# A change to a kernel

A Trainium2 kernel in raw Bass. Each change is traced through the code before it is run; then its result is given, and at the end why.

## The inputs

From the reference program:

~~~python
D_MODEL = 1024
BATCH = 1
SEQ = 512
DEPTH = 1
D_MIX = D_MODEL
D_LRU = D_MIX // 2
LRU_HEADS = 8
LRU_HEAD_DIM = D_LRU // LRU_HEADS
CONV_WIDTH = 4
LRU_C = 8.0
D_FOURIER = D_MIX - D_LRU
FOURIER_GROUPS = 4
FOURIER_GROUP_DIM = D_FOURIER // FOURIER_GROUPS
D_IN_PROJ = 2 * D_LRU + D_FOURIER
N_EXPERTS = 16
CAPACITY_FACTOR = 2
D_FF_EXPERT = 2 * D_MODEL
EPS = 1e-6
CHUNK = 64
LEFT_CHUNKS = 8
BAND_CHUNKS = LEFT_CHUNKS + 1
BAND = BAND_CHUNKS * CHUNK
N_HEADS = 8
HEAD_DIM = 64
ATTN_WIDTH = N_HEADS * HEAD_DIM
MAX_REL = 128
N_REL = CHUNK + MAX_REL
ATTN_SCALE = 1.0 / math.sqrt(HEAD_DIM)
NEG_INF = -1e30
SSM_WIDTH = 512
SSM_GROUP = 16
SSM_GROUPS = SSM_WIDTH // SSM_GROUP
SSM_STATE = 64
DT_MIN = 0.001
DT_MAX = 0.1
NORM_EPS = 1e-6
IN_COLS = 4 * ATTN_WIDTH + 2 * SSM_WIDTH + 2 * D_MODEL
SPLITS = list(np.cumsum([ATTN_WIDTH, ATTN_WIDTH, ATTN_WIDTH, ATTN_WIDTH, SSM_WIDTH, SSM_WIDTH, D_MODEL])[:])
_drawn_inputs = setup_inputs
def setup_inputs(seed=0):
    out = dict(first_inputs(seed))
    for name, value in second_inputs(seed + 1).items():
        if name != "x":
            out[name + "_2"] = value
    return out
def setup_inputs(seed=0):
    import zlib
    import numpy as np
    out = dict(_drawn_inputs(seed))
    spreads = {}
    factors = {'norm1_g': 3.136,
     'conv_b': 2.914,
     'lru_ba_f': 8.0,
     'lru_bx_f': 8.0,
     'lru_ba_b': 8.0,
     'lru_bx_b': 8.0,
     'norm2_g': 3.665,
     'normf_g': 2.712,
     'norm_gain_2': 8.0,
     'rel_bias_2': 8.0,
     'ssm_a_re_2': 64.0,
     'ssm_a_im_2': 64.0,
     'ssm_log_dt_2': 64.0,
     'ssm_b_re_2': 64.0,
     'ssm_b_im_2': 64.0,
     'ssm_c_re_2': 64.0,
     'ssm_c_im_2': 64.0,
     'b_glu_2': 53.947,
     'gate_bias_2': 40.359,
     'final_gain_2': 7.792}
    for name, (base, spread) in spreads.items():
        noise = np.random.default_rng([zlib.crc32(name.encode()), seed]).standard_normal(out[name].shape)
        drawn = base * np.exp(spread * noise) if base else spread * noise
        out[name] = __import__('jax').numpy.asarray(drawn.astype(out[name].dtype))
    for name, factor in factors.items():
        out[name] = (out[name] * factor).astype(out[name].dtype)
    return out
~~~

## The kernel

This version passes the check below. Parts that the changes do not touch are left out, as marked.

~~~python
from contextlib import ExitStack
import numpy as np
import concourse.bass as bass
from concourse import mybir
f32, f32r = mybir.dt.float32, mybir.dt.float32r
ALU = mybir.AluOpType
ACT = mybir.ActivationFunctionType
AX = mybir.AxisListType.X
P = 128
S = 512
D = 1024
TT = S // P
KT = D // P
LRU = D // 2
CT = LRU // P
CONV = 4
CONV_LEFT = CONV // 2
NE = 16
CAP = 2 * S // NE
FF = 2 * D
EPS = 1e-6
GELU_C = 0.7978845608028654
GELU_A = 0.044715
LRU_C = 8.0
HEADS, DH = 8, 64
NREL, CHUNK = 192, 64
SCALE = DH ** -0.5
REL = 256
GRP, SG, NS = 32, 16, 64
T8 = P // SG
NCH = S // T8
GP = GRP // 2
CGP = GP // CT
CG = 2 * CGP
TWO_PI = 2 * np.pi
PI_HI = 6.28125
PI_MID = float(np.float32(np.round((TWO_PI - PI_HI) * 2 ** 20) / 2 ** 20))
PI_LO = float(np.float32(TWO_PI - PI_HI - PI_MID))
ROUND = 1.5 * 2 ** 23
SBUF = 53200
UNIT = 2048
RING = 12
RING2 = 3
B1_UNITS = 13
WIDE = 2 * UNIT
E_UNITS = 12
WIDE_RING = RING // 2
EARLY = 3
MOE_END = B1_UNITS + NE * E_UNITS
COLS = [("g1", KT), ("g2", KT), ("gb2", KT), ("conv_w", CONV * CT), ("conv_b", CT),
        ("bias_lru", 4 * CT), ("lam", 2 * CT), ("b_glu", KT), ("gate_b", 2 * KT),
        ("a_re", GP), ("a_im", GP), ("log_dt", GP), ("skip", CT), ("rb_far", HEADS),
        ("w_router", KT * 2 * NE), ("g2w", KT)]
COL, NCOLS = {}, 0
for _name, _w in COLS:
    COL[_name] = NCOLS
    NCOLS += _w
NCST = 3 * P + CAP + CG
class Jobs:
    def __init__(self, bank_full, unit_used):
        self.bank_full, self.unit_used = bank_full, unit_used
        self.uses, self.told, self.of, self.turn = [0] * 8, [0] * 8, {}, 0
    def add(self, name, bank=None, unit=None):
        if bank is None:
            bank = self.turn
            self.turn = (self.turn + 1) % 8
        if unit is None:
            self.told[bank] += 1
            end = (self.bank_full[bank], self.told[bank])
        else:
            end = (self.unit_used, unit + 1)
        self.of[name] = (bank, self.uses[bank], end)
        self.uses[bank] += 1
    def bank(self, name):
        return self.of[name][0]
    def before(self, name):
        return self.of[name][1]
    def end(self, name):
        return self.of[name][2]
def build(nc, x, cols_d, cst_d, wbd_d, w_in, dft_s, w_out, w_gate, w_up, w_down, gf_d, w_in2, relp,
          bc_d, w_glu, w_ao, w_so, w_out2, gfin_d, out, u_dram, y_dram, x_dram):
    with ExitStack() as ctx:
        base = (nc.sbuf_base + 31) // 32 * 32
        ends = {}
        def area(name, off, *shape, parts=P, dtype=f32):
            n = int(np.prod(shape))
            assert off >= 0 and off + n <= SBUF, (name, off + n)
            ends[name] = off + -(-n // 8) * 8
            v = nc.alloc_sbuf_tensor_at(name, [P, n], dtype, offset=base + 4 * off)[0:parts, :]
            if len(shape) == 1:
                return v
            letters = "abcd"[:len(shape)]
            return v.rearrange(f"p ({' '.join(letters)}) -> p {' '.join(letters)}",
                               **dict(zip(letters[1:], shape[1:])))
        def area_r(name, off, *shape):
            return area(name, off, *shape, dtype=f32r)
        def flat(v):
            return v.rearrange("p a b -> p (a b)")
        ring = [area(f"ring{s}", s * UNIT, UNIT) for s in range(RING)]
        ring_r = [area_r(f"ring{s}_r", s * UNIT, UNIT) for s in range(RING)]
        wide = [area(f"wide{s}", s * WIDE, WIDE) for s in range(WIDE_RING)]
# ... lines 102 to 112 left out
        Z = ends["kneg"]
        ident, dft, slotrow = cst[:, 0:P], cst[:, P:3 * P], cst[:, 3 * P:3 * P + CAP]
        group_of = cst[:, 3 * P + CAP:NCST]
        def col(name, i=0, n=1):
            return cols[:, COL[name] + i:COL[name] + i + n]
# ... lines 118 to 137 left out
        eo = area("eo", ends["actT"], 512)
        score = area("score", ends["xg"], S, parts=NE)
        top = area("top", ends["score"], 8, parts=NE)
        taken = area("taken", ends["top"], S, parts=NE)
        rank = area("rank", ends["taken"], S, parts=NE)
        ones = area("ones", ends["rank"], S, parts=NE)
        logT = area("logT", ends["ones"], P)
        assert ends["logT"] <= ends["eo"]
        early = [area(f"early{i}", ends["eo"] + i * WIDE, WIDE) for i in range(EARLY - 1)]
        early.append(area(f"early{EARLY - 1}", ends["nrm"], WIDE))
        qT = area("qT", 0, CT, S)
        kT = area("kT", (RING2 + 3) * UNIT, CT, S)
        v_s = area("v_s", ends["kT"], TT, LRU)
        zaT = area("zaT", ends["v_s"], CT, S)
        zsT = area("zsT", ends["zaT"], CT, S)
        gaT = area("gaT", ends["zsT"], KT, S)
        assert ends["gaT"] <= RING * UNIT
        hi_b2 = [ring_r[RING2 + 1 + i] for i in range(2)]
        att = area("att", RING * UNIT, TT, S)
        relb = area("relb", ends["att"], HEADS, REL)
        assert ends["relb"] <= ends["xres"]
        pT = area("pT", Z, 10 * P)
        gfin = area("gfin", Z, D)
        rotc = area("rotc", ends["pT"], GP, NCH)
        rots = area("rots", ends["rotc"], GP, NCH)
        mag8 = area("mag8", ends["rots"], GP)
        pw_re = area("pw_re", ends["mag8"], GP, T8 + 1)
# ... lines 165 to 169 left out
        ubuf = area("ubuf", ends["uT"], CG, NCH)
        ybuf = area("ybuf", ends["ubuf"], CG, NCH)
        hbd = area("hbd", ends["ybuf"], 2, CGP, 2, NCH)
        tmp = area("tmp", ends["hbd"], 2, 512)
        wext = area("wext", ends["tmp"], 2, CGP, P)
        wc = area("wc", ends["wext"], 2, CGP, (T8 + 1) * SG)
        st = area("st", ends["wc"], 2, CGP, P)
        kbd = area("kbd", ends["st"], T8 + 1, P)
        gsT = area("gsT", ends["tmp"], KT, S)
        gfb = area("gfb", ends["tmp"], D)
        prep = area("prep", ends["wext"], 24, GP)
        prot = area("prot", ends["prep"], 2, GP, NCH // 2)
        assert ends["gsT"] <= ends["kbd"] and ends["prot"] <= ends["kbd"] and ends["gfb"] <= ends["wext"]
        za_hi = area_r("za_hi", ends["pT"], CT, S)
        y_hi = area_r("y_hi", ends["za_hi"], CT, S)
        ga_hi = area_r("ga_hi", ends["pT"], KT, S)
        ys_hi = area_r("ys_hi", ends["bbd"], CT, S)
        za_lo, y_lo, ys_lo, ga_lo = (area_r(f"{n}_lo", ends[n] - w * S, w, S)
                                     for n, w in (("zaT", CT), ("qT", CT), ("kT", CT), ("gaT", KT)))
        assert ends["ga_hi"] <= ends["bbd"]
        yT = qT
        ysT = kT
        bank = [ctx.enter_context(nc.psum_tensor(f"bank{b}", [P, 512], f32)) for b in range(8)]
        def sem(name):
            return ctx.enter_context(nc.semaphore(name))
        ring_full = [sem(f"ring_full{s}") for s in range(RING)]
        wide_full = [sem(f"wide_full{s}") for s in range(WIDE_RING)]
        early_in = [sem(f"early_in{i}") for i in range(EARLY)]
        unit_used = sem("unit_used")
        w_hi, w_lo = sem("w_hi"), sem("w_lo")
        hi_ready, lo_ready = sem("hi_ready"), sem("lo_ready")
        x_saved, x_back = sem("x_saved"), sem("x_back")
        bank_full = [sem(f"bank_full{b}") for b in range(8)]
        bank_read = [sem(f"bank_read{b}") for b in range(8)]
        x_in = [sem(f"x_in{t}") for t in range(TT)]
        cols_in, cst_in, gf_in, rel_in = sem("cols_in"), sem("cst_in"), sem("gf_in"), sem("rel_in")
        bc_in, gfin_in = sem("bc_in"), sem("gfin_in")
        dve_step, act_step, pool_step = sem("dve_step"), sem("act_step"), sem("pool_step")
        square_sum, root_mean, normed = sem("square_sum"), sem("root_mean"), sem("normed")
        pad_zero, halves, lam_ln, k_ready = (
            sem("pad_zero"), sem("halves"), sem("lam_ln"), sem("k_ready"))
        conv_ready, acts_ready, m2_ready, root_ready, lru_done = (
            sem("conv_ready"), sem("acts_ready"), sem("m2_ready"), sem("root_ready"), sem("lru_done"))
        gelu_in, gelu_tanh, gt_free = sem("gelu_in"), sem("gelu_tanh"), sem("gt_free")
        soft_in, soft_exp, aff_ready, pos_ready = (
            sem("soft_in"), sem("soft_exp"), sem("aff_ready"), sem("pos_ready"))
# ... lines 216 to 226 left out
        jobs = Jobs(bank_full, unit_used)
# ... lines 228 to 232 left out
        W_LRU = 5
# ... lines 234 to 254 left out
        EU = [3, 2, 2, 1, 1, 2, 2, 3]
        EF = [3, 1, 1, 1, 1, 2, 2, 2]
# ... lines 257 to 261 left out
        M = MOE_END
# ... lines 263 to 267 left out
        GELU_STEP = 2 * CT + 2
        STEPS = 12
        for i in range(STEPS):
# ... lines 271 to 283 left out
            if i % 2 == 0 and i < 2 * CT:
                for name in ("st_re", "st_im"):
                    jobs.add(f"{name}_{i // 2}")
            if i % 2 == 1 and i < 2 * CT:
                jobs.add(f"state{i // 2}")
                jobs.add(f"near{i // 2}")
        last_units = [("ao", 0), ("glu", 0), ("glu", 4), ("ao", 4), ("so", 0), ("so", 4)]
        for u, (what, n0) in enumerate(last_units):
            for n in range(n0, n0 + 4):
                jobs.add(f"{what}{n}", unit=M + 20 + u if n == n0 + 3 else None)
        for o in range(8):
            jobs.add(f"fin{o}", unit=M + 29 if o == 7 else None)
        def full(eng, name):
            eng.wait_ge(*jobs.end(name))
        def was_read(eng, name):
            eng.wait_ge(bank_read[jobs.bank(name)], jobs.before(name) + 1)
        def read(name, ins):
            ins.then_inc(bank_read[jobs.bank(name)], 1)
        def slot_of(unit):
            return unit % RING if unit < MOE_END else 1 + (unit - MOE_END) % RING2
        def moe_slot(n):
            assert n < WIDE_RING or n >= WIDE_RING + EARLY
            return (1 + (n if n < WIDE_RING else n - EARLY)) % WIDE_RING
        in_ring = [n for n in range(NE * E_UNITS) if n < WIDE_RING or n >= WIDE_RING + EARLY]
        last_of = {moe_slot(n): B1_UNITS + n for n in in_ring}
        loads_b1 = [sum(u % RING == s for u in range(B1_UNITS)) for s in range(RING)]
        loads_e0 = [sum(moe_slot(n) == s for n in in_ring if n < E_UNITS) for s in range(WIDE_RING)]
        def loaded(eng, unit):
            s = slot_of(unit)
            if unit < MOE_END:
                n = unit // RING + 1
            else:
                n = loads_b1[s] + (unit - MOE_END) // RING2 + 1
            eng.wait_ge(ring_full[s], 16 * n)
        def view(unit, inner):
            return ring[slot_of(unit)].rearrange("p (k n) -> p k n", n=inner)
# ... lines 320 to 324 left out
        def hi_of(unit):
            if unit >= M:
                return hi_b2[(unit - M) % 2]
            if unit in in_units:
                return ring_r[RING - 2 + in_units.index(unit) % 2]
            return hi_dft[unit - 7] if unit < 9 else hi_b1[(unit - 9) % 2]
        def high_stands(eng, tile):
            eng.wait_ge(hi_ready, split_tiles.index(tile) + 1)
        def both_stand(eng, tile):
            if tile in jobs.of:
                was_read(eng, tile)
            else:
                eng.wait_ge(lo_ready, in_sbuf.index(tile) + 1)
        def view_r(v, inner):
            return v.rearrange("p (k n) -> p k n", n=inner)
        def both(unit, inner):
            return view_r(hi_of(unit), inner), view_r(ring_r[slot_of(unit)], inner)
        block = ctx.enter_context(nc.Block())
        @block.sync
        def _(sp):
            def load(unit, src, inner):
                s = slot_of(unit)
                if unit >= MOE_END:
                    v = unit - MOE_END
                    last = last_of[s // 2] if v < RING2 else unit - RING2
                    sp.wait_ge(unit_used, last + 1)
                elif unit >= RING:
                    sp.wait_ge(unit_used, unit - RING + 1)
                sp.dma_start(view(unit, inner), src).then_inc(ring_full[s], 16)
            for t in range(TT):
                sp.dma_start(xres[:, t, :], x[t * P:(t + 1) * P, :]).then_inc(x_in[t], 16)
            w_in_k = w_in.rearrange("(k p) n -> p k n", p=P)
            for i, c in enumerate((0, 1, 4, 5, 2, 3)):
# ... lines 358 to 362 left out
            w_out_m = w_out.rearrange("(m p) n -> p m n", p=P)
            for u, m in enumerate((4, 6, 0, 2)):
                if u in (1, 2):
                    sp.wait_ge(unit_used, in_units[3 + u] + 1)
                if u == 3:
                    sp.wait_ge(unit_used, 9)
                load(9 + u, w_out_m[:, m:m + 2, :], D)
            def load_expert(e, m, dst, arrived):
                if m < KT:
                    w, j = (w_gate, w_up)[m % 2], m // 2
                    src = w[bass.ds(e, 1), 2 * j * P:(2 * j + 2) * P, :].rearrange("a (p i) n -> p (a i n)", i=2)
                else:
                    j = m - KT
                    src = w_down[bass.ds(e, 1), 4 * j * P:(4 * j + 4) * P, :].rearrange("a (p i) n -> p (a i n)", i=4)
                sp.dma_start(dst, src).then_inc(arrived, 16)
            for n in range(2 * E_UNITS):
                e, m = n // E_UNITS, n % E_UNITS
                if WIDE_RING <= n < WIDE_RING + EARLY:
                    i = n - WIDE_RING
                    if i == 0:
                        sp.wait_ge(unit_used, B1_UNITS)
                    elif i == EARLY - 1:
                        sp.wait_ge(*jobs.end("logitT"))
                    load_expert(e, m, early[i], early_in[i])
                    continue
                s = moe_slot(n)
                if n < WIDE_RING:
                    former = 2 * s + 1 if s else B1_UNITS - 1
                elif n < 2 * WIDE_RING + EARLY:
                    former = B1_UNITS + n - WIDE_RING - EARLY
                else:
                    former = B1_UNITS + n - WIDE_RING
                sp.wait_ge(unit_used, former + 1)
                load_expert(e, m, wide[s], wide_full[s])
            with sp.Fori(2, NE) as e:
                for m in range(E_UNITS):
                    s = moe_slot(2 * E_UNITS + m)
                    sp.wait_ge(unit_used, e * E_UNITS + (B1_UNITS + m - WIDE_RING + 1))
                    load_expert(e, m, wide[s], wide_full[s])
            w2 = w_in2.rearrange("(k p) n -> p k n", p=P)
            order = [8, 9, 0, 1, 2, 3, 4, 5, 6, 7, 10, 11] + list(range(12, 20))
            for u, c in enumerate(order):
                load(MOE_END + u, w2[:, :, 256 * c:256 * c + 256], 256)
                if u == RING2 - 1:
                    for t in range(TT):
                        sp.wait_ge(between, t + 1)
                        sp.dma_start(x_dram[t * P:(t + 1) * P, :], xres[:, t, :]).then_inc(x_saved, 16)
            sp.wait_ge(x_saved, 16 * TT)
            sp.wait_ge(*jobs.end(f"pv{HEADS - 1}"))
            sp.dma_start(xres, x_dram.rearrange("(t p) n -> p t n", p=P)).then_inc(x_back, 16)
            k_ao, k_glu, k_so = (w.rearrange("(k p) n -> p k n", p=P) for w in (w_ao, w_glu, w_so))
            for u, (k_w, c) in enumerate(((k_ao, 0), (k_glu, 512), (k_glu, 0), (k_ao, 512), (k_so, 0), (k_so, 512))):
                load(MOE_END + 20 + u, k_w[:, :, c:c + 512], 512)
            for i in range(4):
                load(MOE_END + 26 + i, w_out2.rearrange("(m p) n -> p m n", p=P)[:, 2 * i:2 * i + 2, :], D)
            for t in range(TT):
                sp.wait_ge(final_ready, t + 1)
                sp.dma_start(out[t * P:(t + 1) * P, :], xres[:, t, :]).then_inc(stored, 16)
            sp.wait_ge(stored, 16 * TT)
        @block.tensor
        def _(pe):
            def start(name, **kw):
                b = jobs.bank(name)
                if jobs.before(name):
                    pe.wait_ge(bank_read[b], jobs.before(name))
                return bank[b]
            def finish(name, ins):
                who, _ = jobs.end(name)
                ins.then_inc(who, 1)
            def transposes(prefix, ready0):
                for t in range(TT):
                    pe.wait_ge(normed, ready0 + t + 1)
                    for k in range(KT):
                        b = start(f"{prefix}{k}") if t == 0 else bank[k]
                        last = pe.transpose(b[:, t * P:(t + 1) * P], nrm[:, t, k * P:(k + 1) * P], ident)
                        if t == TT - 1:
                            finish(f"{prefix}{k}", last)
            def split(unit):
                pe.wait_ge(w_lo, split_units.index(unit) + 1)
            def product(dst, a, b, first, last):
                pe.matmul(dst, a[0], b[1], start=first, stop=False)
                pe.matmul(dst, a[1], b[0], start=False, stop=False)
                return pe.matmul(dst, a[0], b[0], start=False, stop=last)
            def project(name, w, c0, rows, kn, tiles=None):
                if tiles is None:
                    b = start(name)
                for k in range(kn):
                    if tiles is not None:
                        both_stand(pe, f"{tiles}{k}")
                        if k == 0:
                            b = start(name)
                    last = product(b[:, :], [v[:, k, c0:c0 + P] for v in w], [v[:, k, :] for v in rows],
                                   k == 0, k == kn - 1)
                finish(name, last)
            def out_project(prefix, rows, unit0, ms, rows_ready):
                for u, m0 in enumerate(ms):
# ... lines 459 to 472 left out
                    if not tail:
                        last.then_inc(unit_used, 1)
            pe.wait_ge(cst_in, 16)
            transposes("xT", 0)
            for what, n in order_b1:
# ... lines 478 to 501 left out
                else:
# ... lines 503 to 508 left out
                    for i in range(2):
# ... lines 510 to 515 left out
                        if i == 0 and n == CT - 1:
                            last.then_inc(unit_used, 1)
                    finish(f"mix{n}", last)
            out_project("out", (mix_hi, mix_lo), 9, (4, 6, 0, 2),
# ... lines 520 to 523 left out
            for k in range(KT):
                was_read(pe, f"h2T{k}")
                for t in range(TT):
                    last = pe.matmul(b[32 * t:32 * t + 32, 0:P], wr[:, k, :], hT[:, k, t * P:(t + 1) * P],
                                     start=(k == 0), stop=(k == KT - 1))
            finish("logitT", last)
            was_read(pe, "logitT")
            b = start("logits")
            finish("logits", pe.transpose(b[:, 0:P], logT, ident))
            pe.wait_ge(aff_ready, 1)
            b = start("scoreT")
            for t in range(TT):
                last = pe.transpose(b[0:NE, t * P:(t + 1) * P], aff[:, t, 0:NE], ident)
            finish("scoreT", last)
            pe.wait_ge(pos_ready, 1)
            b = start("posT")
            for t in range(TT):
                last = pe.transpose(b[:, t * NE:(t + 1) * NE], rank[:, t * P:(t + 1) * P], ident[0:NE, 0:NE])
            finish("posT", last)
            def expert(e, first):
                def bank_free(b, n):
                    pe.wait_ge(bank_read[b], e * EU[b] + (moe_uses[b] + n))
                def arrived(m):
                    if first and WIDE_RING <= m < WIDE_RING + EARLY:
                        pe.wait_ge(early_in[m - WIDE_RING], 16)
                        return early[m - WIDE_RING]
                    s = moe_slot(m if first else E_UNITS + m)
                    if first:
                        pe.wait_ge(wide_full[s], 16 * (1 if m < WIDE_RING else loads_e0[s]))
                    else:
                        pe.wait_ge(wide_full[s], e * 32 + 16 * (loads_e0[s] - 2 + m // WIDE_RING + 1))
                    return wide[s]
                pe.wait_ge(sel_ready, 2 * e + 1)
                bank_free(0, 0)
                for t in range(TT):
                    for q in range(2):
                        last = pe.matmul(bank[0][CAP * q:CAP * q + CAP, :], sel[:, t, :],
                                         nrm[:, t, 512 * q:512 * q + 512], start=(t == 0), stop=(t == TT - 1))
                last.then_inc(bank_full[0], 1)
                pe.wait_ge(sel_ready, 2 * e + 2)
                bank_free(7, 0)
# ... lines 565 to 575 left out
                for m in range(KT):
                    w = arrived(m).rearrange("p (i n) -> p i n", i=2)
                    for i in range(2):
                        k = 2 * (m // 2) + i
                        for q in range(4):
                            o = 64 * (q % 2)
                            last = pe.matmul(bank[1 + 2 * (m % 2) + q // 2][o:o + 64, :], xinT[:, k, :],
                                             w[:, i, q * 512:(q + 1) * 512], start=(k == 0), stop=(k == KT - 1))
                    last.then_inc(unit_used, 1)
                for b in range(2):
                    pe.wait_ge(act_ready, 2 * e + (b + 1))
# ... lines 587 to 593 left out
                for j in range(4):
                    w = arrived(KT + j).rearrange("p (i n) -> p i n", i=4)
                    for i in range(4):
                        at = 64 * (j % 2)
                        for n in range(2):
                            last = pe.matmul(bank[7][64 * n:64 * n + 64, :], actT[:, j // 2 * 4 + i, at:at + 64],
                                             w[:, i, n * 512:n * 512 + 512], start=(j == 0 and i == 0),
                                             stop=(j == 3 and i == 3))
                    last.then_inc(unit_used, 1)
                for o, b in enumerate((0, 7, 1, 2, 3, 4, 5, 6)):
                    t, n = o // 2, o % 2
                    if o == 0:
                        bank_free(7, 2)
                    bank_free(b, EU[b] - 1)
                    pe.matmul(bank[b][:, :], gselT[64 * n:64 * n + 64, t, :], eo[64 * n:64 * n + 64, :],
                              start=True, stop=True).then_inc(bank_full[b], 1)
            expert(0, True)
            with pe.Fori(1, NE) as e:
                expert(e, False)
            transposes("yT", 2 * TT)
            h_both = (hT_hi, hT_lo)
            for n in range(12):
                unit = M + n // 2
                if n % 2 == 0:
                    split(unit)
                project(f"proj{n}", both(unit, 256), (n % 2) * P, h_both, KT, None if n else "yT")
            for u in range(2):
                split(M + 6 + u)
# ... lines 622 to 633 left out
            def head_scores(h):
                r = 64 * (h % 2)
                for q in range(TT):
                    b = start(f"score{h}_{q}")
                    nk = (q + 1) * P
                    finish(f"score{h}_{q}", pe.matmul(b[:, 0:nk], qT[r:r + 64, h // 2, q * P:(q + 1) * P],
                                                      kT[r:r + 64, h // 2, 0:nk], start=True, stop=True))
# ... lines 641 to 660 left out
            def ssm_tables(c):
                pe.wait_ge(wext_ready, c + 1)
                for i, name in enumerate(("st_re", "st_im")):
                    b = start(f"{name}_{c}")
                    for g in range(CGP):
                        last = pe.transpose(b[:, g * P:(g + 1) * P], wext[:, i, g, 0:P], ident)
                    finish(f"{name}_{c}", last)
            def ssm_lags(c):
                pe.wait_ge(bbd_ready, 1)
                pe.wait_ge(wc_ready, c + 1)
                b = start(f"lags_{c}")
                for ri in range(2):
                    for g in range(CGP):
                        last = pe.matmul(b[32 * g:32 * g + 32, 0:P], bbd[:, ri, c * CGP + g, :], wc[:, ri, g, 0:P],
                                         start=(ri == 0), stop=(ri == 1))
                finish(f"lags_{c}", last)
# ... lines 677 to 696 left out
            def ssm_out(c):
                pe.wait_ge(states_ready, c + 1)
                b = start(f"ssm{c}")
                for g in range(CGP):
                    for ri in range(2):
                        last = pe.matmul(b[:, g * P:(g + 1) * P], wc[:, ri, g, SG:SG + P],
                                         hbd[:, ri, g, :, :].rearrange("p a b -> p (a b)"),
                                         start=(ri == 0), stop=(ri == 1))
                finish(f"ssm{c}", last)
# ... lines 706 to 730 left out
        def _(act_e):
            steps = [0]
            def link(ins):
                steps[0] += 1
                ins.then_inc(act_step, 1)
                act_e.wait_ge(act_step, steps[0])
            act_e.dma_start(cst, cst_d).then_inc(cst_in, 16)
            act_e.dma_start(cols, cols_d).then_inc(cols_in, 16)
            def squares(n0, first=None):
                for t in range(TT):
                    if first is not None:
                        first(t)
                    act_e.activation(nrm[:, t, :], xres[:, t, :], ACT.Square,
                                     accum_out=stat[:, n0 + t:n0 + t + 1]).then_inc(square_sum, 1)
            def scaled(prefix, gain):
                for k in range(KT):
                    full(act_e, f"{prefix}{k}")
                    read(f"{prefix}{k}", act_e.activation(hT[:, k, :], bank[k][:, :], ACT.Copy, scale=col(gain, k)))
            def scaled_hi(prefix, gain):
                for k in range(KT):
                    full(act_e, f"{prefix}{k}")
                    tile_hi(hT_hi[:, k, :], bank[k][:, :], scale=col(gain, k))
            def copy_out(name, dst, src=None):
                full(act_e, name)
                read(name, act_e.activation(dst, bank[jobs.bank(name)][:, :] if src is None else src, ACT.Copy))
            def weights_hi(unit):
                loaded(act_e, unit)
                if unit == 9:
                    act_e.wait_ge(gt_free, CT)
                elif unit == 8:
                    act_e.wait_ge(unit_used, 5)
                elif unit in in_units[2:]:
                    act_e.wait_ge(unit_used, in_units[in_units.index(unit) - 2] + 1)
                elif unit in (M, M + 1):
                    s = RING2 + 1 + unit - M
                    act_e.wait_ge(unit_used, last_of[s // 2] + 1)
                elif unit > 1 and unit not in (7, 10):
                    act_e.wait_ge(unit_used, unit - 1)
                act_e.activation(hi_of(unit), ring[slot_of(unit)], ACT.Copy).then_inc(w_hi, 1)
            def tile_hi(dst, src, **kw):
                act_e.activation(dst, src, ACT.Copy, **kw).then_inc(hi_ready, 1)
            squares(0, lambda t: act_e.wait_ge(x_in[t], 16))
            act_e.wait_ge(cols_in, 16)
            weights_hi(0)
# ... lines 775 to 780 left out
            def project_out(n):
                copy_out(f"in{n}", lrux[:, n, CONV_LEFT:CONV_LEFT + S] if n < CT else mixT[:, n if n < 8 else n - 8, :])
# ... lines 783 to 799 left out
            def roots_of(c):
                for d in range(2):
                    act_e.wait_ge(m2_ready, 2 * c + d + 1)
                    act_e.activation(gt[:, d, 3, :], gt[:, d, 3, :], ACT.Sqrt).then_inc(root_ready, 1)
            def mix_out(g):
                full(act_e, f"mix{g}")
                tile_hi(mix_hi[:, CT + g, :], bank[jobs.bank(f"mix{g}")][:, :])
            def gelu_tanhs(c):
                act_e.wait_ge(gelu_in, c + 1)
                act_e.activation(lrux[:, c, 0:S], lrux[:, c, 0:S], ACT.Tanh, scale=GELU_C).then_inc(gelu_tanh, 1)
# ... lines 810 to 873 left out
            with act_e.Fori(0, NE) as e:
                def filled(b, n):
                    act_e.wait_ge(bank_full[b], e * EF[b] + (moe_told[b] + n + 1))
# ... lines 877 to 879 left out
                act_e.activation(flat(gselT), bank[7][:, :], ACT.Copy).then_inc(bank_read[7], 1)
                act_e.wait_ge(unit_used, e * E_UNITS + (B1_UNITS + KT - 1))
                for b in range(2):
                    act_e.activation(th[:, b, :], bank[1 + b][:, :], ACT.Tanh, scale=0.5).then_inc(tanh_ready, 1)
                for b in range(2):
                    filled(5 + b, 0)
                    act_e.activation(actT[:, 4 * b:4 * b + 4, :].rearrange("p a b -> p (a b)"), bank[5 + b][:, :],
                                     ACT.Copy).then_inc(bank_read[5 + b], 1)
                act_e.wait_ge(unit_used, e * E_UNITS + (B1_UNITS + E_UNITS))
                act_e.activation(eo, bank[7][:, :], ACT.Copy).then_inc(bank_read[7], 1)
            weights_hi(M)
# ... lines 891 to 908 left out
            def staged(c):
                name = f"proj{c}"
                full(act_e, name)
                read(name, act_e.activation(uT[:, c, :, :],
                                            bank[jobs.bank(name)][:, :].rearrange("p (j t) -> p t j", t=T8), ACT.Copy))
# ... lines 914 to 925 left out
            for i in range(STEPS):
# ... lines 927 to 966 left out
                if i in (GELU_STEP, GELU_STEP + 1):
                    cs = range(2 * (i - GELU_STEP), 2 * (i - GELU_STEP) + 2)
                    for c in cs:
                        act_e.wait_ge(ygelu_in, c + 1)
                        act_e.activation(tmp[:, c % 2, :], tmp[:, c % 2, :], ACT.Tanh, scale=GELU_C).then_inc(ytanh, 1)
                    for c in cs:
                        act_e.wait_ge(y_ready, c + 1)
# ... lines 974 to 999 left out
        def _(pool):
            steps = [0]
            def link(ins):
                steps[0] += 1
                ins.then_inc(pool_step, 1)
                pool.wait_ge(pool_step, steps[0])
            def roots(n0, count0):
                for t in range(TT):
                    pool.wait_ge(square_sum, count0 + t + 1)
                    c = stat[:, n0 + t:n0 + t + 1]
                    link(pool.tensor_scalar(c, c, 1.0 / D, EPS, ALU.mult, ALU.add))
                    pool.tensor_tensor(stat[:, n0 + 4 + t:n0 + 5 + t], c, stat[:, 62:63], ALU.pow).then_inc(root_mean, 1)
# ... lines 1012 to 1021 left out
            roots(8, TT)
            pool.wait_ge(unit_used, B1_UNITS + WIDE_RING + EARLY)
            pool.dma_start(gfb, gf_d.partition_broadcast(P)).then_inc(gf_in, 16)
            roots(24, 2 * TT)
            pool.wait_ge(bank_full[6], moe_told[6] + NE * EF[6])
            pool.dma_start(bc.rearrange("p a g c -> p (a g c)"), bc_d).then_inc(bc_in, 16)
            roots(32, 3 * TT)
# ... lines 1029 to 1037 left out
            def inputs(c):
                for t in range(T8):
                    pool.dma_start(ubuf[t * SG:(t + 1) * SG, :, :],
                                   u_dram[c * P:(c + 1) * P, t, :].rearrange("(g c) j -> c g j", c=SG)).then_inc(u_in, 16)
# ... lines 1042 to 1048 left out
                def steps_of(pw):
                    return pw[:, cs, ts].unsqueeze(3).to_broadcast([P, CGP, ts.stop - ts.start, SG])
                def chans_of(v):
                    return v[:, cs, :].unsqueeze(2).to_broadcast([P, CGP, ts.stop - ts.start, SG])
# ... lines 1053 to 1085 left out
        def _(dve):
            steps = [0]
            def link(ins):
                steps[0] += 1
                ins.then_inc(dve_step, 1)
                dve.wait_ge(dve_step, steps[0])
            def tt(out_, a, b, op):
                return dve.tensor_tensor(out_, a, b, op)
            def stt(out_, a, s, b, op0, op1):
                return dve.scalar_tensor_tensor(out_, a, s, b, op0, op1)
            def normalise(n0, count0):
                for t in range(TT):
                    dve.wait_ge(root_mean, count0 + t + 1)
                    dve.tensor_scalar(nrm[:, t, :], xres[:, t, :], stat[:, n0 + 4 + t:n0 + 5 + t], None,
                                      ALU.mult).then_inc(normed, 1)
            def weights_lo(unit):
                dve.wait_ge(w_hi, split_units.index(unit) + 1)
                tt(ring_r[slot_of(unit)], ring[slot_of(unit)], hi_of(unit), ALU.subtract).then_inc(w_lo, 1)
            def tile_lo(tile, dst, src, hi):
                high_stands(dve, tile)
                tt(dst, src, hi, ALU.subtract).then_inc(lo_ready, 1)
            def scaled_lo(prefix, gain):
                for k in range(KT):
                    if k >= 3 * KT // 4:
                        full(dve, f"{prefix}{KT - 1}")
                    high_stands(dve, f"{prefix}{k}")
                    read(f"{prefix}{k}", stt(hT_lo[:, k, :], bank[k][:, :], col(gain, k), hT_hi[:, k, :], ALU.mult,
                                             ALU.subtract))
# ... lines 1114 to 1127 left out
            def convolved(c):
                was_read(dve, f"in{c}")
                o = conv[:, c, :]
                link(dve.tensor_scalar(o, lrux[:, c, 0:S], col("conv_w", c), col("conv_b", c), ALU.mult, ALU.add))
                for k in range(1, CONV):
                    last = stt(o, lrux[:, c, k:k + S], col("conv_w", k * CT + c), o, ALU.mult, ALU.add)
                    if k < CONV - 1:
                        link(last)
                last.then_inc(conv_ready, 1)
# ... lines 1137 to 1152 left out
            def mix_low(g):
                high_stands(dve, f"mix{g}")
                read(f"mix{g}", tt(mix_lo[:, CT + g, :], bank[jobs.bank(f"mix{g}")][:, :], mix_hi[:, CT + g, :],
                                   ALU.subtract))
            def gated_lru(c):
                dve.wait_ge(gelu_tanh, c + 1)
                link(stt(mixT[:, c, :], lrux[:, c, 0:S], 1.0, mixT[:, c, :], ALU.add, ALU.mult))
                stt(mixT[:, c, :], mixT[:, c, :], 0.5, conv[:, c, :], ALU.mult, ALU.mult).then_inc(lru_done, 1)
# ... lines 1161 to 1196 left out
            def residual(prefix, scale):
                for o in range(8):
                    name = f"{prefix}{o}"
                    r = xres[:, o // 2, o % 2 * 512:o % 2 * 512 + 512]
                    full(dve, name)
                    read(name, stt(r, bank[jobs.bank(name)][:, :], scale, r, ALU.mult, ALU.add))
# ... lines 1203 to 1232 left out
            def select(e):
                return tt(sel, posT[:, :, bass.ds(e, 1)].to_broadcast([P, TT, CAP]),
                          slotrow.unsqueeze(1).to_broadcast([P, TT, CAP]), ALU.is_equal)
            def gated(e):
                return tt(gsel, sel.unsqueeze(2).to_broadcast([P, TT, 2, CAP]),
                          aff[:, :, bass.ds(e, 1)].unsqueeze(3).to_broadcast([P, TT, 2, CAP]), ALU.mult)
# ... lines 1239 to 1241 left out
            with dve.Fori(0, NE) as e:
                def filled(b, n):
                    dve.wait_ge(bank_full[b], e * EF[b] + (moe_told[b] + n + 1))
# ... lines 1245 to 1249 left out
                for b in range(2):
                    dve.wait_ge(tanh_ready, 2 * e + (b + 1))
                    stt(th[:, b, :], th[:, b, :], 1.0, bank[1 + b][:, :], ALU.add, ALU.mult).then_inc(bank_read[1 + b], 1)
                dve.wait_ge(unit_used, e * E_UNITS + (B1_UNITS + KT))
                for b in range(2):
                    dve.wait_ge(bank_read[1 + b], e * EU[1 + b] + (moe_uses[1 + b] + 1))
# ... lines 1256 to 1265 left out
            for t in range(TT):
                dve.wait_ge(root_mean, 2 * TT + t + 1)
                stt(xres[:, t, :], xres[:, t, :], stat[:, 28 + t:29 + t], gfb, ALU.mult, ALU.mult).then_inc(between, 1)
            normalise(32, 3 * TT)
            weights_lo(M)
            weights_lo(M + 1)
            scaled_lo("yT", "gb2")
            def p(n):
                return prep[:, n, :]
            def cmul(dst, a, b, s):
                tt(s[0], a[0], b[0], ALU.mult)
                tt(s[1], a[1], b[1], ALU.mult)
                tt(s[2], a[0], b[1], ALU.mult)
                link(tt(s[3], a[1], b[0], ALU.mult))
                tt(dst[0], s[0], s[1], ALU.subtract)
                link(tt(dst[1], s[2], s[3], ALU.add))
# ... lines 1282 to 1316 left out
            def per_chan(v):
                return v.unsqueeze(2).to_broadcast([P, GP, SG])
# ... lines 1319 to 1360 left out
                def steps_of(pw):
                    return pw[:, cs, T8 - 1::-1].unsqueeze(3).to_broadcast([P, CGP, T8, SG])
                def chans_of(v):
                    return v[:, cs, :].unsqueeze(2).to_broadcast([P, CGP, T8, SG])
# ... lines 1365 to 1412 left out
            def gelu_end(c):
                dve.wait_ge(ytanh, c + 1)
                stt(yT[:, c, :], tmp[:, c % 2, :], 1.0, yT[:, c, :], ALU.add, ALU.mult).then_inc(y_ready, 1)
                dve.wait_ge(y_ready, c + 1)
            for i in range(STEPS):
                if i < HEADS:
                    if i:
                        full(dve, f"probT{i - 1}_2")
                    for q in range(TT):
# ... lines 1422 to 1431 left out
                        dve.tensor_reduce(stat[:, 40 + q:41 + q], att[:, q, 0:nk], AX, ALU.max,
                                          negate=True).then_inc(max_ready, 1)
                    for q in range(TT):
                        nk = (q + 1) * P
# ... lines 1436 to 1484 left out
            def attention_out(d):
                name = f"ao{d}"
                full(dve, name)
                was_read(dve, f"gate{2 * CT + d}")
                read(name, stt(gaT[:, d, :], gaT[:, d, :], 1.0, bank[jobs.bank(name)][:, :], ALU.add, ALU.mult))
# ... lines 1490 to 1494 left out
            for c in range(CT):
# ... lines 1496 to 1502 left out
                stt(ysT[:, c, :].rearrange("p (j t) -> p t j", t=T8), tmp[:, 1, :].rearrange("p (t j) -> p t j", t=T8),
                    0.25, zsT[:, c, :].rearrange("p (j t) -> p t j", t=T8), ALU.mult, ALU.mult).then_inc(glu_ready, 1)
                dve.wait_ge(glu_ready, c + 1)
            for c in range(CT):
# ... lines 1507 to 1511 left out
            for d in range(KT):
# ... lines 1513 to 1521 left out
                was_read(dve, f"ao{d}")
                tt(gaT[:, d, :], gaT[:, d, :], gsT[:, d, :], ALU.add).then_inc(merged, 1)
            tile_lo(f"ga{KT - 1}", ga_lo[:, KT - 1, :], gaT[:, KT - 1, :], ga_hi[:, KT - 1, :])
            for u in range(27, 30):
# ... lines 1526 to 1532 left out
def lay_out(i):
    f = {k: np.ascontiguousarray(np.asarray(v)) for k, v in i.items()}
    def tiles(v):
        return v.reshape(-1, P).T
    def pairs(v):
        return v.reshape(GP, 2, NS, -1).transpose(1, 2, 0, 3).reshape(P, GP, -1)
# ... lines 1539 to 1561 left out
    cst = np.concatenate([np.eye(P), np.cos(ang), np.sin(ang), np.tile(np.arange(CAP), (P, 1)),
# ... lines 1563 to 1574 left out
def kernel(**inputs):
# ... lines 1576 to 1579 left out
    for name, a in lay_out(inputs).items():
        a = np.ascontiguousarray(a)
        arrays[f"in_{name}"] = a
        args.append(nc.dram_tensor(f"in_{name}", a.shape, mybir.dt.from_np(a.dtype), kind="ExternalInput").ap())
    args.append(nc.dram_tensor("out", (S, D), f32, kind="ExternalOutput").ap())
    args.append(nc.dram_tensor("u_scratch", (LRU, T8, NCH), f32, kind="Internal").ap())
    args.append(nc.dram_tensor("y_scratch", (LRU, T8, NCH), f32, kind="Internal").ap())
    args.append(nc.dram_tensor("x_scratch", (S, D), f32, kind="Internal").ap())
# ... lines 1588 to 1591 left out
~~~

## The check

Each version is built for the chip and then run in the instruction-level simulator with its race detector on. The run must end, and the outputs must be finite and agree with the reference within bounds. A version can fail by a data race, a semaphore race, a deadlock, NaN or inf, wrong values, a read of memory that it has not written, or a refusal by the build. The simulator fills memory that was never written with NaN and refuses most reads of bytes that still belong to an earlier tile.

## Change 1, to the kernel above

~~~diff
--- before.py
+++ after.py
@@ -46,6 +46,10 @@
 E_UNITS = 12
 WIDE_RING = RING // 2
 EARLY = 3
+MOE_RING = WIDE_RING + EARLY
+TURN = 3
+FIRST = (1, 2, 3, 4, 5, 0)
+B2_RING, B2_HI = (8, 9, 10), (11, 0)
 MOE_END = B1_UNITS + NE * E_UNITS
 COLS = [("g1", KT), ("g2", KT), ("gb2", KT), ("conv_w", CONV * CT), ("conv_b", CT),
         ("bias_lru", 4 * CT), ("lam", 2 * CT), ("b_glu", KT), ("gate_b", 2 * KT),
@@ -145,14 +149,14 @@
         assert ends["logT"] <= ends["eo"]
         early = [area(f"early{i}", ends["eo"] + i * WIDE, WIDE) for i in range(EARLY - 1)]
         early.append(area(f"early{EARLY - 1}", ends["nrm"], WIDE))
-        qT = area("qT", 0, CT, S)
-        kT = area("kT", (RING2 + 3) * UNIT, CT, S)
-        v_s = area("v_s", ends["kT"], TT, LRU)
-        zaT = area("zaT", ends["v_s"], CT, S)
-        zsT = area("zsT", ends["zaT"], CT, S)
-        gaT = area("gaT", ends["zsT"], KT, S)
+        qT = area("qT", 1 * UNIT, CT, S)
+        kT = area("kT", 2 * UNIT, CT, S)
+        v_s = area("v_s", 3 * UNIT, TT, LRU)
+        zaT = area("zaT", 4 * UNIT, CT, S)
+        zsT = area("zsT", 5 * UNIT, CT, S)
+        gaT = area("gaT", 6 * UNIT, KT, S)
         assert ends["gaT"] <= RING * UNIT
-        hi_b2 = [ring_r[RING2 + 1 + i] for i in range(2)]
+        hi_b2 = [ring_r[s] for s in B2_HI]
         att = area("att", RING * UNIT, TT, S)
         relb = area("relb", ends["att"], HEADS, REL)
         assert ends["relb"] <= ends["xres"]
@@ -176,10 +180,10 @@
         st = area("st", ends["wc"], 2, CGP, P)
         kbd = area("kbd", ends["st"], T8 + 1, P)
         gsT = area("gsT", ends["tmp"], KT, S)
-        gfb = area("gfb", ends["tmp"], D)
+        gfb = area("gfb", ends[f"early{EARLY - 2}"], D)
         prep = area("prep", ends["wext"], 24, GP)
         prot = area("prot", ends["prep"], 2, GP, NCH // 2)
-        assert ends["gsT"] <= ends["kbd"] and ends["prot"] <= ends["kbd"] and ends["gfb"] <= ends["wext"]
+        assert ends["gsT"] <= ends["kbd"] and ends["prot"] <= ends["kbd"]
         za_hi = area_r("za_hi", ends["pT"], CT, S)
         y_hi = area_r("y_hi", ends["za_hi"], CT, S)
         ga_hi = area_r("ga_hi", ends["pT"], KT, S)
@@ -193,8 +197,7 @@
         def sem(name):
             return ctx.enter_context(nc.semaphore(name))
         ring_full = [sem(f"ring_full{s}") for s in range(RING)]
-        wide_full = [sem(f"wide_full{s}") for s in range(WIDE_RING)]
-        early_in = [sem(f"early_in{i}") for i in range(EARLY)]
+        moe_full = [sem(f"moe_full{s}") for s in range(MOE_RING)]
         unit_used = sem("unit_used")
         w_hi, w_lo = sem("w_hi"), sem("w_lo")
         hi_ready, lo_ready = sem("hi_ready"), sem("lo_ready")
@@ -300,14 +303,10 @@
         def read(name, ins):
             ins.then_inc(bank_read[jobs.bank(name)], 1)
         def slot_of(unit):
-            return unit % RING if unit < MOE_END else 1 + (unit - MOE_END) % RING2
-        def moe_slot(n):
-            assert n < WIDE_RING or n >= WIDE_RING + EARLY
-            return (1 + (n if n < WIDE_RING else n - EARLY)) % WIDE_RING
-        in_ring = [n for n in range(NE * E_UNITS) if n < WIDE_RING or n >= WIDE_RING + EARLY]
-        last_of = {moe_slot(n): B1_UNITS + n for n in in_ring}
+            return unit % RING if unit < MOE_END else B2_RING[(unit - MOE_END) % RING2]
+        moe_ring = [wide[s] for s in FIRST] + early
+        last_of = {s: MOE_END - MOE_RING + (i - NE * E_UNITS) % MOE_RING for i, s in enumerate(FIRST)}
         loads_b1 = [sum(u % RING == s for u in range(B1_UNITS)) for s in range(RING)]
-        loads_e0 = [sum(moe_slot(n) == s for n in in_ring if n < E_UNITS) for s in range(WIDE_RING)]
         def loaded(eng, unit):
             s = slot_of(unit)
             if unit < MOE_END:
@@ -375,30 +374,23 @@
                     j = m - KT
                     src = w_down[bass.ds(e, 1), 4 * j * P:(4 * j + 4) * P, :].rearrange("a (p i) n -> p (a i n)", i=4)
                 sp.dma_start(dst, src).then_inc(arrived, 16)
-            for n in range(2 * E_UNITS):
-                e, m = n // E_UNITS, n % E_UNITS
-                if WIDE_RING <= n < WIDE_RING + EARLY:
-                    i = n - WIDE_RING
-                    if i == 0:
-                        sp.wait_ge(unit_used, B1_UNITS)
-                    elif i == EARLY - 1:
-                        sp.wait_ge(*jobs.end("logitT"))
-                    load_expert(e, m, early[i], early_in[i])
-                    continue
-                s = moe_slot(n)
+            for n in range(E_UNITS):
                 if n < WIDE_RING:
-                    former = 2 * s + 1 if s else B1_UNITS - 1
-                elif n < 2 * WIDE_RING + EARLY:
-                    former = B1_UNITS + n - WIDE_RING - EARLY
-                else:
-                    former = B1_UNITS + n - WIDE_RING
-                sp.wait_ge(unit_used, former + 1)
-                load_expert(e, m, wide[s], wide_full[s])
-            with sp.Fori(2, NE) as e:
-                for m in range(E_UNITS):
-                    s = moe_slot(2 * E_UNITS + m)
-                    sp.wait_ge(unit_used, e * E_UNITS + (B1_UNITS + m - WIDE_RING + 1))
-                    load_expert(e, m, wide[s], wide_full[s])
+                    s = FIRST[n]
+                    sp.wait_ge(unit_used, 2 * s + 2 if s else B1_UNITS)
+                elif n == WIDE_RING:
+                    sp.wait_ge(unit_used, B1_UNITS)
+                elif n == MOE_RING - 1:
+                    sp.wait_ge(*jobs.end("logitT"))
+                elif n >= MOE_RING:
+                    sp.wait_ge(unit_used, B1_UNITS + n - MOE_RING + 1)
+                load_expert(0, n, moe_ring[n % MOE_RING], moe_full[n % MOE_RING])
+            with sp.Fori(0, NE // TURN) as i:
+                for r in range(TURN):
+                    for m in range(E_UNITS):
+                        n = (r + 1) * E_UNITS + m
+                        sp.wait_ge(unit_used, i * (TURN * E_UNITS) + (B1_UNITS + n - MOE_RING + 1))
+                        load_expert(i * TURN + (r + 1), m, moe_ring[n % MOE_RING], moe_full[n % MOE_RING])
             w2 = w_in2.rearrange("(k p) n -> p k n", p=P)
             order = [8, 9, 0, 1, 2, 3, 4, 5, 6, 7, 10, 11] + list(range(12, 20))
             for u, c in enumerate(order):
@@ -540,19 +532,15 @@
             for t in range(TT):
                 last = pe.transpose(b[:, t * NE:(t + 1) * NE], rank[:, t * P:(t + 1) * P], ident[0:NE, 0:NE])
             finish("posT", last)
-            def expert(e, first):
+            def expert(e, i, r):
+                first = i is None
                 def bank_free(b, n):
                     pe.wait_ge(bank_read[b], e * EU[b] + (moe_uses[b] + n))
                 def arrived(m):
-                    if first and WIDE_RING <= m < WIDE_RING + EARLY:
-                        pe.wait_ge(early_in[m - WIDE_RING], 16)
-                        return early[m - WIDE_RING]
-                    s = moe_slot(m if first else E_UNITS + m)
-                    if first:
-                        pe.wait_ge(wide_full[s], 16 * (1 if m < WIDE_RING else loads_e0[s]))
-                    else:
-                        pe.wait_ge(wide_full[s], e * 32 + 16 * (loads_e0[s] - 2 + m // WIDE_RING + 1))
-                    return wide[s]
+                    n = m if first else (r + 1) * E_UNITS + m
+                    loads = 16 * (n // MOE_RING + 1)
+                    pe.wait_ge(moe_full[n % MOE_RING], loads if first else i * (16 * TURN * E_UNITS // MOE_RING) + loads)
+                    return moe_ring[n % MOE_RING]
                 pe.wait_ge(sel_ready, 2 * e + 1)
                 bank_free(0, 0)
                 for t in range(TT):
@@ -607,9 +595,10 @@
                     bank_free(b, EU[b] - 1)
                     pe.matmul(bank[b][:, :], gselT[64 * n:64 * n + 64, t, :], eo[64 * n:64 * n + 64, :],
                               start=True, stop=True).then_inc(bank_full[b], 1)
-            expert(0, True)
-            with pe.Fori(1, NE) as e:
-                expert(e, False)
+            expert(0, None, 0)
+            with pe.Fori(0, NE // TURN) as i:
+                for r in range(TURN):
+                    expert(i * TURN + (r + 1), i, r)
             transposes("yT", 2 * TT)
             h_both = (hT_hi, hT_lo)
             for n in range(12):
@@ -762,7 +751,7 @@
                 elif unit in in_units[2:]:
                     act_e.wait_ge(unit_used, in_units[in_units.index(unit) - 2] + 1)
                 elif unit in (M, M + 1):
-                    s = RING2 + 1 + unit - M
+                    s = B2_HI[unit - M]
                     act_e.wait_ge(unit_used, last_of[s // 2] + 1)
                 elif unit > 1 and unit not in (7, 10):
                     act_e.wait_ge(unit_used, unit - 1)
~~~

### Trace

1. Hunks in order.
 - Constants: `MOE_RING = 9`, `TURN = 3`, `FIRST`, `B2_RING = (8, 9, 10)`, `B2_HI = (11, 0)`.
 - Areas: `qT, kT, v_s, zaT, zsT, gaT` move to ring slots 1 to 7; `hi_b2` takes slots 11 and 0.
 - `gfb` moves from `ends["tmp"]` to the end of `early1`; its `wext` assertion goes.
 - Semaphores: `wide_full` and `early_in` become nine `moe_full`.
 - `slot_of`, `moe_ring`, `last_of` are rewritten; `loads_e0` and `moe_slot` go.
 - SP: expert loads use a nine-position ring, with a loop of five trips of three experts.
 - PE: `expert(e, i, r)`, a new `arrived`, and the same five-trip loop.
 - ACT: `weights_hi` takes `s` from `B2_HI`.

2. Constants and trip counts. `NE * E_UNITS` is 192. Expert 0 is peeled; `NE // TURN` is 5, and 1 + 5 · 3 = 16 experts. One trip is 36 units, exactly four rounds of nine, so `n % MOE_RING` with `n = (r + 1) * E_UNITS + m` names the right position on every trip: global n is `36 i + n`, and 36 is 0 mod 9. The last unit is i=4, n=47, global 191, at expert 4 · 3 + 3 = 15. No expert is missed or repeated.

3. New B2 areas. Slots are 2048 words. `qT` is 4 · 512 = 2048, as are `kT`, `v_s`, `zaT` and `zsT`, one slot each for 1 to 5. `gaT` is 8 · 512 = 4096, slots 6 and 7, ending at 8 · 2048, below `RING * UNIT`. Loads use 8, 9, 10 and the high halves 11 and 0. The twelve slots are disjoint. `y_lo`, `za_lo`, `ys_lo` and `ga_lo` are computed from `ends[...]`, so they move with their tensors. The first writes of these tensors come after `transposes("yT", 2 * TT)`, which PE issues behind all experts and which depends on normalised results of the last combine; the weights in wide 0 to 3 have been consumed by then.

4. SP, expert 0. For n=0..5, `s` is 1,2,3,4,5,0 and the waits are 4,6,8,10,12,13. The old `former + 1` was `2 * s + 2`, or `B1_UNITS` for slot 0: identical numbers. n=6 waits 13, n=7 follows on the same sequencer, and n=8 waits for `logitT`, as the old `early` branch did. n=9,10,11 wait 14,15,16, the uses of n=0,1,2, whose places they take. These are engine-attached increments on the consuming matmuls. The Trainium skill says in its TensorE page that matmuls complete in program order, so the count stands for the earlier uses too.

5. SP loop. At i=0, r=0, m=0, n=12: wait 13 + 12 − 9 + 1 = 17, the end of unit n=3, position 3, wide 4. At i=2, r=1, m=5, n=29: global 101, wait 72 + 13 + 21 = 106, that is global use 92, and 92 = 101 − 9. At i=4, n=47: wait 144 + 13 + 39 = 196, the use of global 182, and 182 mod 9 = 191 mod 9 = 2. Every overwrite waits for exactly the former occupant.

6. `moe_full` counts. In expert 0, n=0..8 wait 16 and n=9..11 wait 32. In the loop the wait is `i * (16 * TURN * E_UNITS // MOE_RING) + loads` = 64 i + 16(n // 9 + 1). At i=0, n=12: 32, the second load of position 3. At i=2, n=29: 128 + 64 = 192, the twelfth load; global 101 // 9 + 1 = 12. At i=4, n=47: 256 + 96 = 352; 191 // 9 + 1 = 22, and 22 · 16 = 352. Could a later load fill the count while an earlier one is still landing? The DMA page of the Trainium skill warns of two DMAs sharing one semaphore. Here the next load of a position is issued only after the use of the previous one, which itself waited for the full count; one load per semaphore is in flight.

7. Deadlock question: SP's stream is in order. It needs use n−9 before load n, and PE's use of n−9 needs only loads up to n−9, issued earlier. The single wait off this chain, `logitT`, sits before expert 0 in PE order and needs no expert load. There is no cycle.

8. Do the early areas now live longer than their neighbours allow? `early0` and `early1` start at `ends["eo"]`, and `score` to `logT` end at or below it by assertion. `early2` starts at `ends["nrm"]`. Lines 118 to 137 hold much of that layout and are left out. In the former code all three were loaded together in expert 0 while `sel` and `xinT` were written and read, so those do not overlap them; `th` and `actT` were written before `early2` was used, so they do not overlap it. `eo` is written later, but it is tied to `actT` below and `early0` above, so overlap with `early2` would drag `actT` in as well. The visible tensor that did occupy such space after expert 0's early use was `gfb`, loaded at unit count 22; it is moved.

9. New `gfb`. It starts where `early1` ends, 1024 words. Pool writes it by `pool.dma_start(gfb, ...)` under `gf_in`; DVE reads it at `stt(xres..., gfb, ...)`, the same name (the `gf_in` wait is in unseen lines the diff leaves untouched). Its start at count 22 is after the B1 and router work, because experts follow `posT` in PE order. Can later writers reach it early? `bc` is loaded after `roots(24)` and may overlap DVE's `gfb` read in time; `bc` sits in the table run from Z, and lines 165 to 169 hide its offset. Printed widths place `ubuf`, declared after that gap, before `tmp`; the old location beyond `tmp` was safe, and the new one follows 8192 words of early weights. The `yT` tiles `hT_hi` and `hT_lo` are written after normalisation, behind `between`. No overlapping access is seen. The fit within 53200 words cannot be summed; `area` asserts it, and only 1024 words follow `early1`.

10. `last_of`. `MOE_END` is 205. For i=3 (wide 4): 196 + (3 − 192) % 9 = 196 + 0, unit 196, n=183, position 3. i=4 (wide 5): 197. i=5 (wide 0): 198. i=0: 202, n=189, position 0. i=1 and 2: 203 and 204. All are the true last occupants.

11. B2 loads and highs. Units M, M+1 take slots 8, 9 and wait 197; M+2 takes slot 10 and waits 198. High M writes slot 11 after 198; high M+1 writes slot 0 after 199. All are on the matching wide area. M+3 onwards keeps `unit - RING2`. `loaded` uses `loads_b1[s]`: units 8, 9, 10 loaded those slots once, so M waits 32 on `ring_full[8]`, as the actual second load brings. Later highs still alternate with `(unit - M) % 2`.

12. Expressions. `e` in PE is now `i * TURN + (r + 1)`, feeding `e * EU[b] + ...` and `2 * e + 1`; SP gives it to `bass.ds`. At i=0, r=0 it is 1, and it reaches 15, so `sel_ready` and `bank_read` waits equal the former ones. These are affine forms of the kind already lowered for loop values. `expert` is partly left out; its printed head accepts the three arguments used at both calls.

13. Weighing. Counts, reuse waits and slot handover agree on first, middle and last trips, and no fault was met. The riskiest new access is the repeated loading of the early areas through all experts; `sp.wait_ge(unit_used, i * (TURN * E_UNITS) + (B1_UNITS + n - MOE_RING + 1))` closes it against the reader, and the move of `gfb` closes it against the visible neighbour. What remains is the unseen layout: whether 1024 words fit past `early1` and lie clear of others. The forecast is that the version passes.

Verdict before the run: it passes the check (chance of passing: 84 in 100).

### Result

The version deadlocked.

~~~text
DeadlockException: Deadlock detected!
simulate(): machine quiescent with 51 timeline(s) still parked — deadlock:
  core 0 I-1572: parked on SemWait { wait: SyncWait { sync_type: semaphore, id: 116, ant_name: Some("moe_full4"), wait_mode: sem_ge_imm, wait_value: Some(96), wait_reg: None }, receive_overhead_ns: 29 }
  core 0 I-276: parked on SemWait { wait: SyncWait { sync_type: semaphore, id: 121, ant_name: Some("unit_used"), wait_mode: sem_ge_reg, wait_value: None, wait_reg: Some("SP_tmp_273") }, receive_overhead_ns: 0 }
  core 0 I-4632: parked on SemWait { wait: SyncWait { sync_type: semaphore, id: 121, ant_name: Some("unit_used"), wait_mode: sem_ge_reg, wait_value: None, wait_reg: Some("Activation_tmp_4629") }, receive_overhead_ns: 8 }
[cut]
~~~

## Trying a fix

The printed part of the message, which is cut, shows `moe_full4` awaited at an immediate 96, while the two `unit_used` waits use registers. Inside `expert(e, i, r)` the change made `i` the trip variable, but the body has `for i in range(2)` around the matmuls. `arrived` closes over that name. After m=0 it is the Python integer 1, so in expert 1, m=1 gives n=13, position 4, and 1 · 64 + 32 = 96 instead of 32. Only units 4 and 13 can have arrived there, 32 in all; load 22 waits for the use of 13, a cycle. After `for i in range(4)` the name would be 3, wrong likewise. A repair must keep the trip value for every call of `arrived`. Binding it, and `r`, as defaults at the definition covers both loops in one line.

~~~diff
--- before.py
+++ after.py
@@ -537,5 +537,5 @@
                 def bank_free(b, n):
                     pe.wait_ge(bank_read[b], e * EU[b] + (moe_uses[b] + n))
-                def arrived(m):
+                def arrived(m, i=i, r=r):
                     n = m if first else (r + 1) * E_UNITS + m
                     loads = 16 * (n // MOE_RING + 1)
~~~

The defaults are taken before either inner loop runs, so every wait is again 64 per trip plus `loads`, and expert 1, m=1 waits for 32. Expert 0 keeps its branch through `first`. The patch adds no storage or count. The risk is a fault that the early deadlock hid: an overlap of the moved `gfb` or of the B2 areas with unseen neighbours. The handover counts checked out, so a pass is likelier. Chance of passing: 84 in 100.

The patched version passed the check.

The pass confirms that the rebound trip value was the fault and that the remaining counts let the kernel end within bounds; the patched version was not run on a chip. The patch cures the fault: the nested function keeps the loop's own `i` and `r`. It adds no wait and gives up no part of the change. SP's loop over the same trips rebinds neither name in the printed lines, so no second place shows.

## Why change 1 failed

Python's closure rule, seen in the code, decides the case: a nested function reads an enclosing local when it is called, not when it is defined. Before the change `arrived` read `first` and `e`, which the printed loops do not rebind. The wrong immediate is in the built program, so a chip would hang as well: the Trainium skill's page on debugging hangs lists unsatisfiable semaphore waits as a cause (not run).

The trace in hindsight. The forecast was wrong. Step 6 evaluated "64 i + 16(n // 9 + 1)" with `i` as the loop trip at every call. It never checked which value the name holds when `arrived` is called. Its samples n=12, 29 and 47 were worked from the formula; working n=13 from the code, in the order in which the body runs, would have shown the fault.

Step 12 accepted the call because "its printed head accepts the three arguments" and did not read the printed body for rebinding.

Step 7's claim "There is no cycle" rested on step 6, so it was false too. So was its "PE's use of n−9 needs only loads up to n−9": the use of n=13 asked for six loads of its position where two had been issued. Step 13's "Counts, reuse waits and slot handover agree" repeated the error for the counts. Step 6's argument about one load in flight per semaphore was made for the intended counts, which the patched version restores.

To carry over. When a change makes a nested function read a name of the enclosing function, search the enclosing body for loops or assignments that rebind that name before a call, and work the nested function's wait at the second call as well as the first.
